# Mixer tail on the tensor engine (last attention transpose against the output projection) and the per-round level loads of the expert loop on the scalar and tensor engines

A Trainium2 kernel in raw Bass, reviewed for correctness before it was run.

## The reference

~~~python
import math
import jax, jax.numpy as jnp
from jax import lax
import numpy as np
D_MODEL = 1024
BATCH = 1
SEQ = 1024
DEPTH = 1
D_MIX = D_MODEL
D_ATTN = D_MIX // 2
D_POOL = D_MIX - D_ATTN
N_DIFF_HEADS = 4
DIFF_QK_DIM = D_ATTN // (2 * N_DIFF_HEADS)
DIFF_V_DIM = 2 * DIFF_QK_DIM
POOL_WINDOWS = (2, 4, 8, 16)
N_POOL_GROUPS = len(POOL_WINDOWS)
POOL_GROUP_DIM = D_POOL // N_POOL_GROUPS
D_IN_PROJ = 3 * D_ATTN + D_POOL
N_EXPERTS = 32
TOP_K = 4
D_FF = D_MODEL
SWIGLU_LIMIT = 7.0
SWIGLU_ALPHA = 1.702
Q_BLOCK = 128
MOE_BLOCK = 128
RMS_EPS = 1e-5
kernel_name = "hymba_style_diffattn_pool_moe_block"
def rmsnorm(x, g):
    xf = x.astype(jnp.float32)
    y = xf * lax.rsqrt(jnp.mean(xf * xf, axis=-1, keepdims=True) + RMS_EPS)
    return (y * g.astype(jnp.float32)).astype(x.dtype)
def diff_attention(q, k, v, lam, subln_g, lambda_init):
    B, S, H, _, DK = q.shape
    nb = S // Q_BLOCK
    qb = jnp.moveaxis(q.reshape(B, nb, Q_BLOCK, H, 2, DK), 1, 0)
    key_pos = jnp.arange(S)
    scale = DK ** -0.5
    def one_block(args):
        i, q_i = args
        q_pos = i * Q_BLOCK + jnp.arange(Q_BLOCK)
        s = jnp.einsum('bqhmd,bkhmd->bhmqk', q_i, k,
                       preferred_element_type=jnp.float32) * scale
        causal = key_pos[None, :] <= q_pos[:, None]
        s = jnp.where(causal, s, -jnp.inf)
        p = jax.nn.softmax(s, axis=-1)
        a = p[:, :, 0] - lam * p[:, :, 1]
        return jnp.einsum('bhqk,bkhd->bqhd', a.astype(v.dtype), v)
    o = lax.map(one_block, (jnp.arange(nb), qb))
    o = jnp.moveaxis(o, 0, 1).reshape(B, S, H, DIFF_V_DIM)
    o = rmsnorm(o, subln_g) * (1.0 - lambda_init)
    return o.reshape(B, S, H * DIFF_V_DIM)
def multiscale_pool(u, w_pool, b_pool, pool_scale):
    B, S, _ = u.shape
    uf = u.astype(jnp.float32).reshape(B, S, N_POOL_GROUPS, POOL_GROUP_DIM)
    csum = jnp.cumsum(uf, axis=1)
    pos1 = jnp.arange(1, S + 1)
    outs = []
    for g, w in enumerate(POOL_WINDOWS):
        c = csum[:, :, g]
        c_prev = jnp.pad(c, ((0, 0), (w, 0), (0, 0)))[:, :S]
        cnt = jnp.minimum(pos1, w).astype(jnp.float32)[None, :, None]
        outs.append((c - c_prev) / cnt - uf[:, :, g])
    z = jnp.stack(outs, axis=2).astype(u.dtype)
    y = jnp.einsum('bsgc,gcd->bsgd', z, w_pool) + b_pool
    return y.reshape(B, S, D_POOL) * pool_scale
def moe(h, router_w, router_b, w_gate, b_gate, w_up, b_up, w_down, b_down):
    T = h.shape[0]
    logits = (h @ router_w + router_b).astype(jnp.float32)
    top_vals, top_idx = lax.top_k(logits, TOP_K)
    gates = jax.nn.softmax(top_vals, axis=-1)
    A = T * TOP_K
    flat_e = top_idx.reshape(A)
    flat_tok = jnp.arange(A, dtype=jnp.int32) // TOP_K
    flat_g = gates.reshape(A)
    order = jnp.argsort(flat_e)
    sorted_e = flat_e[order]
    counts = jnp.bincount(flat_e, length=N_EXPERTS)
    padded = ((counts + MOE_BLOCK - 1) // MOE_BLOCK) * MOE_BLOCK
    group_start = jnp.cumsum(counts) - counts
    padded_end = jnp.cumsum(padded)
    padded_start = padded_end - padded
    dest = padded_start[sorted_e] + (jnp.arange(A) - group_start[sorted_e])
    n_blocks = (A + N_EXPERTS * (MOE_BLOCK - 1) + MOE_BLOCK - 1) // MOE_BLOCK
    P = n_blocks * MOE_BLOCK
    slot_tok = jnp.zeros((P,), jnp.int32).at[dest].set(flat_tok[order])
    slot_gate = jnp.zeros((P,), jnp.float32).at[dest].set(flat_g[order])
    block_expert = jnp.clip(
        jnp.searchsorted(padded_end, jnp.arange(n_blocks) * MOE_BLOCK, side='right'),
        0, N_EXPERTS - 1)
    def expert_block(args):
        e, tok, g = args
        xb = h[tok]
        gate = jnp.minimum(xb @ w_gate[e] + b_gate[e], SWIGLU_LIMIT)
        up = jnp.clip(xb @ w_up[e] + b_up[e], -SWIGLU_LIMIT, SWIGLU_LIMIT)
        act = gate * jax.nn.sigmoid(SWIGLU_ALPHA * gate) * (up + 1.0)
        y = act @ w_down[e] + b_down[e]
        return y * g.astype(y.dtype)[:, None]
    ys = lax.map(expert_block, (block_expert,
                                slot_tok.reshape(n_blocks, MOE_BLOCK),
                                slot_gate.reshape(n_blocks, MOE_BLOCK)))
    return jnp.zeros_like(h).at[slot_tok].add(ys.reshape(P, h.shape[1]))
def setup_inputs(seed: int = 0) -> dict:
    key = jax.random.key(seed)
    ks = jax.random.split(key, 24)
    f32 = jnp.float32
    L = DEPTH
    def nrm(k, shape, scale):
        return jax.random.normal(k, shape, f32) * scale
    return {
        "x": nrm(ks[0], (BATCH, SEQ, D_MODEL), 1.0),
        "norm1_g": 1.0 + nrm(ks[1], (L, D_MODEL), 0.02),
        "w_in": nrm(ks[2], (L, D_MODEL, D_IN_PROJ), D_MODEL ** -0.5),
        "lambda_q1": nrm(ks[3], (L, DIFF_QK_DIM), 0.1),
        "lambda_k1": nrm(ks[4], (L, DIFF_QK_DIM), 0.1),
        "lambda_q2": nrm(ks[5], (L, DIFF_QK_DIM), 0.1),
        "lambda_k2": nrm(ks[6], (L, DIFF_QK_DIM), 0.1),
        "subln_g": 1.0 + nrm(ks[7], (L, DIFF_V_DIM), 0.02),
        "w_pool": nrm(ks[8], (L, N_POOL_GROUPS, POOL_GROUP_DIM, POOL_GROUP_DIM), POOL_GROUP_DIM ** -0.5),
        "b_pool": nrm(ks[9], (L, N_POOL_GROUPS, POOL_GROUP_DIM), 0.01),
        "pool_scale": 1.0 + nrm(ks[10], (L, D_POOL), 0.02),
        "w_out": nrm(ks[11], (L, D_MIX, D_MODEL), D_MIX ** -0.5),
        "norm2_g": 1.0 + nrm(ks[12], (L, D_MODEL), 0.02),
        "router_w": nrm(ks[13], (L, D_MODEL, N_EXPERTS), D_MODEL ** -0.5),
        "router_b": nrm(ks[14], (L, N_EXPERTS), 0.01),
        "w_gate": nrm(ks[15], (L, N_EXPERTS, D_MODEL, D_FF), D_MODEL ** -0.5),
        "b_gate": nrm(ks[16], (L, N_EXPERTS, D_FF), 0.01),
        "w_up": nrm(ks[17], (L, N_EXPERTS, D_MODEL, D_FF), D_MODEL ** -0.5),
        "b_up": nrm(ks[18], (L, N_EXPERTS, D_FF), 0.01),
        "w_down": nrm(ks[19], (L, N_EXPERTS, D_FF, D_MODEL), D_FF ** -0.5),
        "b_down": nrm(ks[20], (L, N_EXPERTS, D_MODEL), 0.01),
        "final_g": 1.0 + nrm(ks[21], (D_MODEL,), 0.02),
    }
def reference(x, norm1_g, w_in, lambda_q1, lambda_k1, lambda_q2, lambda_k2, subln_g,
              w_pool, b_pool, pool_scale, w_out, norm2_g, router_w, router_b,
              w_gate, b_gate, w_up, b_up, w_down, b_down, final_g):
    B, S, D = x.shape
    for l in range(DEPTH):
        lambda_init = 0.8 - 0.6 * math.exp(-0.3 * l)
        lam = (jnp.exp(jnp.sum(lambda_q1[l].astype(jnp.float32) * lambda_k1[l].astype(jnp.float32)))
               - jnp.exp(jnp.sum(lambda_q2[l].astype(jnp.float32) * lambda_k2[l].astype(jnp.float32)))
               + lambda_init)
        h = rmsnorm(x, norm1_g[l])
        proj = h @ w_in[l]
        q, k, v, u = jnp.split(proj, [D_ATTN, 2 * D_ATTN, 3 * D_ATTN], axis=-1)
        q = q.reshape(B, S, N_DIFF_HEADS, 2, DIFF_QK_DIM)
        k = k.reshape(B, S, N_DIFF_HEADS, 2, DIFF_QK_DIM)
        v = v.reshape(B, S, N_DIFF_HEADS, DIFF_V_DIM)
        attn_out = diff_attention(q, k, v, lam, subln_g[l], lambda_init)
        pool_out = multiscale_pool(u, w_pool[l], b_pool[l], pool_scale[l])
        x = x + jnp.concatenate([attn_out, pool_out], axis=-1) @ w_out[l]
        h = rmsnorm(x, norm2_g[l])
        y = moe(h.reshape(B * S, D), router_w[l], router_b[l], w_gate[l], b_gate[l],
                w_up[l], b_up[l], w_down[l], b_down[l])
        x = x + y.reshape(B, S, D)
    return rmsnorm(x, final_g)
_drawn_inputs = setup_inputs
def setup_inputs(seed=0):
    import zlib
    import numpy as np
    out = dict(_drawn_inputs(seed))
    spreads = {}
    factors = {'lambda_q2': 34.365,
     'b_gate': 8.0,
     'b_up': 22.425,
     'b_down': 8.0,
     'final_g': 7.554,
     'b_pool': 2.893}
    for name, (base, spread) in spreads.items():
        noise = np.random.default_rng([zlib.crc32(name.encode()), seed]).standard_normal(out[name].shape)
        drawn = base * np.exp(spread * noise) if base else spread * noise
        out[name] = __import__('jax').numpy.asarray(drawn.astype(out[name].dtype))
    for name, factor in factors.items():
        out[name] = (out[name] * factor).astype(out[name].dtype)
    return out
~~~

## The kernel before

This version passed the check below.

Parts that the change does not touch are left out, as marked.

~~~python
import numpy as np
import concourse.bass as bass
import concourse.mybir as mybir
from concourse.alu_op_type import AluOpType as ALU
from contextlib import ExitStack
ACT = mybir.ActivationFunctionType
AX = mybir.AxisListType.X
F32, F32R, BF16, I32, U32 = mybir.dt.float32, mybir.dt.float32r, mybir.dt.bfloat16, mybir.dt.int32, mybir.dt.uint32
P = 128
S, D = 1024, 1024
TB, KC = S // P, D // P
D_ATTN, HEADS, DQK, DV = 512, 4, 64, 128
POOLS = 4
WMAX = 2 ** POOLS
LAMBDA_INIT = 0.8 - 0.6
EPS = 1e-5
E, TOPK = 32, 4
LIMIT, ALPHA = 7.0, 1.702
HALF = 512
SLOTS = 256
ITEMS = (S * TOPK + E * (SLOTS - 1)) // SLOTS
LEVELS = (64, 96, 112, 128, 144, 160, 192, 256)
ONE_HALF = sum(n <= P for n in LEVELS)
PAD = SLOTS
ROWS = S + PAD
GROUPS = 6
MASKED = -1e30
MAGIC = 0x5F3759DF
class Order:
# ... lines 30 to 34 left out
    def need(self):
        if isinstance(self.base, int) and not self.base + self.n:
            return
        self.eng.wait_ge(self.sem, self.base + self.n)
def bcast(ap, n):
    return ap.unsqueeze(2).broadcast_to([ap.shape[0], ap.shape[1], n])
def repeat(ap, n):
    return ap.unsqueeze(1).broadcast_to([ap.shape[0], n, ap.shape[1]])
def rsqrt_mean(eng, order, out, sums, tmp, n, extra=1.0):
    v, t, y = tmp[:, 0], tmp[:, 1], tmp[:, 2]
# ... lines 45 to 59 left out
def mixer(nc, d, keep, rows):
    with ExitStack() as ctx:
        sb = lambda name, shape, dt=F32: ctx.enter_context(nc.sbuf_tensor(name, shape, dt))
        sem = lambda name: ctx.enter_context(nc.semaphore(name))
        ps = ctx.enter_context(nc.psum_tensor("ps_mixer", [P, 8, HALF], F32))
# ... lines 65 to 109 left out
        scored, biased, exped, combined = sem("scored"), sem("biased"), sem("exped"), sem("combined")
        turned, turn_ev, o_done, o_out, o_norm, oT_done, mixed = (sem(n) for n in ("turned", "turn_ev", "o_done", "o_out", "o_norm", "oT_done", "mixed"))
        x1_ready, h2_ready, sq2, router_mm, router_ev = (sem(n) for n in ("x1_ready", "h2_ready", "sq2", "router_mm", "router_ev"))
        st = [sem(f"st{i}") for i in range(2 * TB)]
# ... lines 114 to 116 left out
        jobs += [("pool", g, q, "dve") for g in range(POOLS) for q in range(2)]
        first_out = len(jobs)
        jobs += [("out", b, n, "dve") for b in range(TB) for n in range(2)]
        jobs += [("norm2", q, k, "act" if k % 2 else "dve") for q in range(2) for k in range(KC)]
        tile_of = {"q": 0, "k": 1, "u": 2, "v": 3}
        def emptied(n):
            who = jobs[n][3]
            return who, sum(j[3] == who for j in jobs[:n + 1])
        units = [(i, h) for i in range(TB) for h in range(HEADS)]
        turns = [sum(-(-(i + 1) // 4) for i, h in units[:u]) for u in range(len(units) + 1)]
        with nc.Block() as block:
            @block.sync
# ... lines 129 to 184 left out
            def _(act):
# ... lines 186 to 200 left out
                def empty(n):
                    what, a, b, who = jobs[n]
                    if who != "act":
                        return
                    act.wait_ge(job_done, n + 1)
                    bank = ps[:, n % 8, :]
# ... lines 207 to 219 left out
                    ins.then_inc(ev["act"], 1)
                for n in range(first_out):
                    empty(n)
                def exps(step):
# ... lines 224 to 240 left out
                def mix(i):
                    act.wait_ge(oT_done, i + 1)
                    act.activation(mixT[:, 0:HEADS, i * P:(i + 1) * P], ps[:, 6 + i % 2, :].rearrange(
                        "p (h t) -> p h t", h=HEADS), ACT.Copy, scale=g_sub).then_inc(mixed, 1)
                exps(0)
                exps(1)
                for u, (i, h) in enumerate(units):
                    if u + 1 < len(units):
                        exps(2 * u + 2)
                        exps(2 * u + 3)
# ... lines 251 to 254 left out
                for b in range(TB):
# ... lines 256 to 258 left out
                    act.activation(junk, x[:, b, :], ACT.Square, accum_out=ss[:, b:b + 1]).then_inc(sq2, 1)
                for n in range(first_out, len(jobs)):
                    empty(n)
            @block.vector
            def _(dve):
# ... lines 264 to 291 left out
                def empty(n):
                    what, a, b, who = jobs[n]
                    if who != "dve":
                        return
                    dve.wait_ge(job_done, n + 1)
                    bank = ps[:, n % 8, :]
# ... lines 298 to 311 left out
                    elif what == "out":
                        xs = x[:, a, b * HALF:(b + 1) * HALF]
                        dve.tensor_tensor(xs, bank, xs, ALU.add).then_inc(x1_ready, 1)
                        return
                    else:
                        ins = dve.tensor_copy(h2T[:, b, a * HALF:(a + 1) * HALF], bank)
                    ins.then_inc(ev["dve"], 1)
                for n in range(first_out - 8):
                    empty(n)
                dve.wait_ge(ev["act"], emptied(39)[1])
                dve.wait_ge(ev["dve"], emptied(38)[1])
                for g in range(POOLS):
# ... lines 324 to 336 left out
                    dve.scalar_tensor_tensor(uT[:, g, WMAX:S], src[:, WMAX:S], 1.0 / 2 ** (g + 1), uT[:, g, WMAX:S],
                                             ALU.mult, ALU.subtract).then_inc(pooled, 1)
                for n in range(first_out - 8, first_out):
                    empty(n)
                def bias(step):
# ... lines 342 to 373 left out
                for u, (i, h) in enumerate(units):
                    combine(u)
                    if u + 1 < len(units):
                        bias(2 * u + 2)
                        bias(2 * u + 3)
                    if h == 1 and i >= 1:
                        take_out(i - 1)
                take_out(TB - 1)
                for n in range(first_out, first_out + 16):
                    empty(n)
                dve.wait_ge(g2_in, 16)
                for half in range(2):
# ... lines 386 to 389 left out
                    for b in range(4 * half, 4 * half + 4):
                        dve.scalar_tensor_tensor(xn[:, b, :], x[:, b, :], rstd[:, b:b + 1], g2[:, :], ALU.mult,
                                                 ALU.mult).then_inc(h2_ready, 1)
                for n in range(first_out + 16, len(jobs)):
                    empty(n)
                dve.wait_ge(router_mm, 1)
# ... lines 396 to 400 left out
            def _(pe):
# ... lines 402 to 405 left out
                def bank_for(n):
                    if n >= 8 and n != first_out:
                        if jobs[n - 8][0] == "out":
                            pe.wait_ge(x1_ready, n - 8 - first_out + 1)
                        elif n - 8 < first_out <= n:
                            pass
                        else:
                            who, count = emptied_no_out(n - 8)
                            pe.wait_ge(ev[who], count)
                    return ps[:, n % 8, :]
                def emptied_no_out(n):
                    who = jobs[n][3]
                    return who, sum(j[3] == who and j[0] != "out" for j in jobs[:n + 1])
                for n in range(first_out):
                    what, a, b, _ = jobs[n]
                    if what in tile_of and (a, b) == (0, 0):
# ... lines 422 to 441 left out
                    ins.then_inc(job_done, 1)
                pe.wait_ge(ev["dve"], emptied_no_out(first_out - 1)[1])
                pe.wait_ge(ev["act"], sum(j[3] == "act" for j in jobs[:first_out]))
                def scores(step):
                    u, m = divmod(step, 2)
# ... lines 447 to 450 left out
                    for c in range(0, (i + 1) * P, HALF):
                        w = min(HALF, (i + 1) * P - c)
                        ins = pe.matmul(ps[:, 2 * m + c // HALF, 0:w], qkT[part, 0, h, i * P:(i + 1) * P],
                                        qkT[part, 1, h, c:c + w], start=True, stop=True)
                    ins.then_inc(scored, 1)
                def turn_out(i):
                    pe.wait_ge(o_norm, i + 1)
                    for h in range(HEADS):
                        ins = pe.transpose(ps[:, 6 + i % 2, h * P:(h + 1) * P], ot[:, h * P:(h + 1) * P], ident[:, :])
                    ins.then_inc(oT_done, 1)
                def turn(u):
                    i, h = units[u]
                    pe.wait_ge(combined, u + 1)
                    for t in range(0, i + 1, 4):
                        tb = turns[u] + t // 4
                        if tb >= 2:
                            pe.wait_ge(turn_ev, tb - 1)
                        for k in range(t, min(t + 4, i + 1)):
                            ins = pe.transpose(ps[:, 4 + tb % 2, (k - t) * P:(k - t + 1) * P],
                                               comb[:, u % 2, k * P:(k + 1) * P], ident[:, :])
                        ins.then_inc(turned, 1)
                def values(u):
                    i, h = units[u]
                    pe.wait_ge(turn_ev, turns[u + 1])
                    if h == 0 and i >= 2:
                        pe.wait_ge(mixed, i - 1)
                    for k in range(i + 1):
                        ins = pe.matmul(ps[:, 6 + i % 2, h * P:(h + 1) * P], combT[u % 2][:, k, :], v[:, k, h * P:(h + 1) * P],
                                        start=k == 0, stop=k == i)
                    if h == HEADS - 1:
                        ins.then_inc(o_done, 1)
                scores(0)
                scores(1)
                for u, (i, h) in enumerate(units):
                    if u + 1 < len(units):
                        scores(2 * u + 2)
                        scores(2 * u + 3)
                    turn(u)
                    if h == HEADS - 1 and i >= 1:
                        turn_out(i - 1)
                    if u:
                        values(u - 1)
                values(len(units) - 1)
                turn_out(TB - 1)
                pe.wait_ge(mixed, TB)
                pe.wait_ge(w_in[4], 16)
                pe.wait_ge(w_in[5], 16)
                for n in range(first_out, len(jobs)):
                    what, a, b, _ = jobs[n]
                    bank = bank_for(n)
                    if what == "out":
                        for k in range(KC):
                            ins = pe.matmul(bank, mixT[:, k, a * P:(a + 1) * P], ring[:, b, k, :], start=k == 0, stop=k == KC - 1)
                    else:
                        pe.wait_ge(h2_ready, 4 * a + 4)
                        for t in range(4):
                            ins = pe.transpose(bank[:, t * P:(t + 1) * P], xn[:, 4 * a + t, b * P:(b + 1) * P], ident[:, :])
                    ins.then_inc(job_done, 1)
                pe.wait_ge(ev["dve"], emptied_no_out(len(jobs) - 2)[1])
                pe.wait_ge(ev["act"], emptied_no_out(len(jobs) - 1)[1])
                pe.wait_ge(rw_in, 16)
                for b in range(TB):
                    for k in range(KC):
                        ins = pe.matmul(ps[:, 0, b * E:(b + 1) * E], h2T[:, k, b * P:(b + 1) * P], rw[:, k, :],
                                        start=k == 0, stop=k == KC - 1)
                ins.then_inc(router_mm, 1)
def routing(nc, d, keep, rows, r):
    with ExitStack() as ctx:
        sb = lambda name, shape, dt=F32: ctx.enter_context(nc.sbuf_tensor(name, shape, dt))
        sem = lambda name: ctx.enter_context(nc.semaphore(name))
        ps = ctx.enter_context(nc.psum_tensor("ps_routing", [P, 4, HALF], F32))
        tri, ones = sb("tri", [P, P]), sb("ones", [P, P])
        iota_i, iota_e = sb("iota_i", [P, SLOTS], I32), sb("iota_e", [P, E])
        small_i, small = sb("small_i", [P, 4 + 2 * TB], I32), sb("small", [P, 4])
        bias_rows = sb("bias_rows", [E, 3, D])
        top, where = sb("top", [P, TB, 8]), sb("where", [P, TB, 8], U32)
        where_f, gates = sb("where_f", [P, TB, 8]), sb("gates", [P, TB, TOPK])
        total = sb("total", [P, TB])
        hit, member = sb("hit", [P, TB, E]), sb("member", [P, TB, E])
        gate = sb("gate_f32", [P, TB, E])
        off = sb("off", [P, TB + 1, E])
        blocks, ends, starts = sb("blocks", [P, E]), sb("ends", [P, E]), sb("starts", [P, E])
        ones_e, hit_e, prod = sb("ones_e", [P, E]), sb("hit_e", [P, E]), sb("prod", [P, E])
        item = sb("item", [P, 8])
        meta_i = sb("meta_i", [P, 4], I32)
        made, biases_in, topped, exped = sem("made"), sem("biases_in"), sem("topped"), sem("exped_g")
        order_s, member_ready, rank_mm, bias_mm, meta_ready = (sem(n) for n in ("order_r", "member_ready", "rank_mm", "bias_mm", "meta_ready"))
        meta_st, meta_ld = sem("meta_st"), sem("meta_ld")
        with nc.Block() as block:
            @block.gpsimd
            def _(pool):
                pool.memset(tri[:, :], 1.0).then_inc(made, 1)
                pool.memset(ones[:, :], 1.0).then_inc(made, 1)
# ... lines 544 to 550 left out
                pool.memset(small_i[:, 3:4], 0).then_inc(made, 1)
                pool.memset(r.meta[:, :, :], 0).then_inc(made, 1)
                pool.wait_ge(made, 10)
                pool.affine_select(out=tri[:, :], in_=tri[:, :], compare_op=ALU.is_ge, fill=0.0, base=-1,
                                   pattern=[[1, P]], channel_multiplier=-1).then_inc(made, 1)
            @block.sync
            def _(sp):
# ... lines 558 to 560 left out
                with nc.allow_non_contiguous_dma("a column becomes a row"):
                    sp.dma_start(rows.meta.rearrange("a p -> p a"), meta_i[:, 0:3]).then_inc(meta_st, 16)
                sp.wait_ge(meta_st, 16)
                sp.dma_start(r.meta[0:1, :, 1:1 + P], rows.meta.rearrange("(o a) p -> o a p", o=1)).then_inc(meta_ld, 16)
                sp.wait_ge(meta_ld, 16)
            @block.scalar
# ... lines 567 to 583 left out
            def _(dve):
# ... lines 585 to 674 left out
                o.did(dve.tensor_scalar(item[:, 5:6], item[:, 4:5], 0.0, None, ALU.is_gt))
                for n in LEVELS[:-1]:
                    o.need()
                    o.did(dve.scalar_tensor_tensor(item[:, 5:6], item[:, 4:5], float(n), item[:, 5:6], ALU.is_gt, ALU.add))
# ... lines 679 to 681 left out
                o.did(dve.tensor_copy(meta_i[:, 0:1], item[:, 5:6]))
                o.did(dve.tensor_copy(meta_i[:, 1:2], item[:, 6:7]))
                o.did(dve.tensor_copy(meta_i[:, 2:3], ends[:, E - 1:E]))
                o.need()
                dve.sem_inc(meta_ready, 1)
                dve.wait_ge(bias_mm, 1)
                o.did(dve.tensor_copy(r.bias[:, 0:2].rearrange("p i m e -> p (i m e)"), ps[:, 2, :]))
                o.did(dve.tensor_copy(r.bias[:, 2].rearrange("p m e -> p (m e)"), ps[:, 3, 0:KC * E]))
                o.need()
def experts(nc, d, keep, rows, r):
    with ExitStack() as ctx:
        sb = lambda name, shape, dt=F32: ctx.enter_context(nc.sbuf_tensor(name, shape, dt))
        sem = lambda name: ctx.enter_context(nc.semaphore(name))
        ps = ctx.enter_context(nc.psum_tensor("ps_experts", [P, 8, HALF], F32))
        w = [sb(f"w_tile{g}", [P, KC, HALF]) for g in range(GROUPS)]
        onehot = sb("onehot", [P, TB, SLOTS], BF16)
        slot_col = sb("slot_col", [P, TB])
        tab_next, tab_now, tab_last = (sb(n, [P, 4], I32) for n in ("tab_next", "tab_now", "tab_last"))
        found, idx_f = sb("found", [P, 2, 6]), sb("idx_f", [P, 4, 2])
        bias = sb("bias_now", [P, 3, KC])
        xg = sb("xg", [P, 2, D])
        xT = sb("xT", [P, KC, SLOTS])
        gt, ut, sg = (sb(n, [P, 4, SLOTS]) for n in ("gt", "ut", "sg"))
        aT = sb("aT", [P, KC, SLOTS])
        yT = sb("yT", [P, KC, SLOTS])
        y = sb("y", [P, 2, D])
        pair = [ps[:, 2 * i:2 * i + 2, :].rearrange("p a (b n) -> p (a b) n", n=SLOTS) for i in range(3)]
        PAIR = (0, 1, 2, 0, 2, 1)
        side = 6
        def pair_free_at(j, g):
            before = [h for h in range(-GROUPS, g) if PAIR[h % GROUPS] == PAIR[g]][-1]
            return j * GROUPS + before + 4
        def turn_bank(q):
            return ps[:, (side, side + 1, 2, 3)[q], :].rearrange("p (a n) -> p a n", a=2)
        w_ready = [sem(f"w_ready{g}") for g in range(GROUPS)]
        onehot_ready, idx_mm, idx_ready = sem("onehot_ready"), sem("idx_mm"), sem("idx_ready")
        gathered, scattered, rows_out = sem("gathered"), sem("scattered"), sem("rows_out")
        xT_mm, xT_ready, group_done, pair_free = sem("xT_mm"), sem("xT_ready"), sem("group_done"), sem("pair_free")
        g_ready, sg_ready, a_ready = sem("g_ready"), sem("sg_ready"), sem("a_ready")
        back_mm, y_ready, tab_ready, order_s, passed = sem("back_mm"), sem("y_ready"), sem("tab_ready"), sem("order_e"), sem("passed")
        def level(eng, n):
            return eng.value_load(r.meta[0:1, 0, bass.ds(n, 1)] if not isinstance(n, int) else r.meta[0:1, 0, n:n + 1],
                                  min_val=0, max_val=len(LEVELS))
        def expert(eng, n):
            return eng.value_load(r.meta[0:1, 1, bass.ds(n, 1)] if not isinstance(n, int) else r.meta[0:1, 1, n:n + 1],
                                  min_val=0, max_val=E - 1)
        def at_level(eng, lv, body, lo=1, hi=len(LEVELS)):
            if lo == hi:
                body(LEVELS[lo - 1])
                return
            mid = (lo + hi) // 2
            with eng.If(lv > mid):
                at_level(eng, lv, body, mid + 1, hi)
            with eng.Else():
                at_level(eng, lv, body, lo, mid)
        def halves(eng, lv, body):
            with eng.If(lv > ONE_HALF):
                body(2)
            with eng.Else():
                body(1)
        def rounds(eng, body):
            last = eng.value_load(r.meta[0:1, 2, 1:2], min_val=1, max_val=ITEMS)
            with eng.Fori(0, ITEMS + 1) as j:
                with eng.If(j <= last):
                    body(j)
                    eng.sem_inc(passed, 1)
        def hold(eng, s, value):
            eng.wait_ge(s, value)
            eng.sem_inc(passed, 1)
        sources = [(d["w_gate"], 0), (d["w_up"], 0), (d["w_gate"], 1), (d["w_up"], 1), (d["w_down"], 0), (d["w_down"], 1)]
        with nc.Block() as block:
            @block.sync
            def _(sp):
                def load(e, g):
                    src, c = sources[g]
                    at = src[0, bass.ds(e, 1), :, c * HALF:(c + 1) * HALF].rearrange("o (k p) n -> p (o k) n", p=P)
                    sp.dma_start(w[g][:, :, :], at).then_inc(w_ready[g], 16)
                e0 = expert(sp, 1)
                for g in range(GROUPS):
                    if g == 2:
                        sp.wait_ge(gathered, 32)
                    load(e0, g)
                def body(j):
                    lv, e = level(sp, j + 2), expert(sp, j + 2)
                    with sp.If(lv > 0):
                        for g in range(GROUPS):
                            sp.wait_ge(group_done, j * GROUPS + g + 1)
# ... lines 769 to 771 left out
            def _(pool):
                def gather(j, n_halves):
                    for h in range(n_halves):
                        pool.indirect_dma_start(out=xg[:, h, :], out_offset=None, in_=rows.h2[:, :],
                                                in_offset=bass.IndirectOffsetOnAxis(ap=tab_next[:, h:h + 1].bitcast(U32), axis=0)
                                                ).then_inc(gathered, 32 // n_halves)
                def scatter(j, n_halves):
                    for h in range(n_halves):
                        hold(pool, y_ready, j * 2 + h + 1)
                        pool.indirect_dma_start(out=rows.x1[:, :],
                                                out_offset=bass.IndirectOffsetOnAxis(ap=tab_last[:, h:h + 1].bitcast(U32), axis=0),
                                                in_=y[:, h, :], in_offset=None, compute_op=ALU.add
                                                ).then_inc(scattered, 32 // n_halves)
                pool.sem_inc(rows_out, 1)
                hold(pool, idx_ready, 1)
                halves(pool, level(pool, 1), lambda nh: gather(-1, nh))
                def body(j):
                    last_lv, next_lv = level(pool, j), level(pool, j + 2)
                    with pool.If(next_lv > 0):
                        hold(pool, idx_ready, j + 2)
                        hold(pool, xT_mm, j * 4 + 4)
                        halves(pool, next_lv, lambda nh: gather(j, nh))
                    with pool.If(last_lv > 0):
                        hold(pool, tab_ready, j + 1)
                        halves(pool, last_lv, lambda nh: scatter(j, nh))
                        hold(pool, scattered, j * 32)
                    pool.sem_inc(rows_out, 1)
                rounds(pool, body)
            @block.scalar
            def _(act):
                act.sem_inc(y_ready, 2)
                def turn_in(j, nh):
                    for q in range(4):
                        act.wait_ge(xT_mm, (j + 1) * 4 + q + 1)
                        act.copy(xT[:, 2 * q:2 * q + 2, 0:nh * P], turn_bank(q)[:, :, 0:nh * P]).then_inc(xT_ready, 1)
                def sigmoid(j, nh, c):
                    act.wait_ge(g_ready, j * 2 + c + 1)
                    act.activation(sg[:, :, 0:nh * P], gt[:, :, 0:nh * P], ACT.Sigmoid, scale=ALPHA).then_inc(sg_ready, 1)
                def back(j, h, count):
                    act.wait_ge(tab_ready, j + 1)
                    act.wait_ge(back_mm, j * 2 + h + 1)
                    act.wait_ge(rows_out, j + 1)
                    act.activation(y[:, h, :].rearrange("p (a n) -> p a n", a=2), ps[:, side:side + 2, :], ACT.Copy,
                                   scale=tab_last[:, 2 + h:3 + h].bitcast(F32)).then_inc(y_ready, count)
                halves(act, level(act, 1), lambda nh: turn_in(-1, nh))
                def body(j):
                    last_lv, lv, next_lv = level(act, j), level(act, j + 1), level(act, j + 2)
                    with act.If(lv > 0):
                        halves(act, lv, lambda nh: sigmoid(j, nh, 0))
                    with act.If(last_lv > 0):
                        with act.If(last_lv > ONE_HALF):
                            back(j, 0, 1)
                        with act.Else():
                            back(j, 0, 2)
                    with act.If(lv > 0):
                        halves(act, lv, lambda nh: sigmoid(j, nh, 1))
                    with act.If(last_lv > ONE_HALF):
                        back(j, 1, 1)
                    with act.If(next_lv > 0):
                        halves(act, next_lv, lambda nh: turn_in(j, nh))
                rounds(act, body)
            @block.vector
            def _(dve):
                dve.sem_inc(pair_free, 3)
                STEPS = 3 + 11 + 6 + 2 + 2
                o = Order(dve, order_s)
                def match(j):
                    e = expert(dve, j + 2)
                    o.did(dve.tensor_copy(slot_col[:, :], r.slot[:, :, bass.ds(e, 1)].rearrange("p b o -> p (b o)")))
                    o.did(dve.tensor_copy(r.tok_gate[:, :, 2:5], r.gate[:, :, :, bass.ds(e, 1)].rearrange("p b c o -> p b (c o)")))
                    step = 0.0 if isinstance(j, int) else float(SLOTS)
                    o.did(dve.tensor_scalar(r.iota[:, :], r.iota[:, :], step, None, ALU.add))
                    o.need()
                    for b in range(TB):
                        o.did(dve.tensor_scalar(onehot[:, b, :], r.iota[:, :], slot_col[:, b:b + 1], None, ALU.is_equal))
                    o.need()
                    dve.sem_inc(onehot_ready, 1)
                def table(j):
                    token, empty, gate_sum = idx_f[:, 0], idx_f[:, 1], idx_f[:, 2]
                    dve.wait_ge(idx_mm, j + 2)
                    o.did(dve.tensor_copy(found[:, :, :].rearrange("p h c -> p (h c)"), ps[:, side, 0:12]))
                    o.need()
                    o.did(dve.tensor_tensor(token, found[:, :, 0], found[:, :, 1], ALU.add))
                    o.did(dve.tensor_tensor(gate_sum, found[:, :, 2], found[:, :, 3], ALU.add))
                    o.need()
                    o.did(dve.tensor_scalar(empty, token, 0.0, None, ALU.is_equal))
                    o.did(dve.tensor_tensor(tab_next[:, 2:4].bitcast(F32), gate_sum, found[:, :, 4], ALU.add))
                    o.need()
                    o.did(dve.tensor_tensor(empty, empty, r.pad[:, :], ALU.mult))
                    o.need()
# ... lines 862 to 891 left out
                def body(j):
                    lv, next_lv = level(dve, j + 1), level(dve, j + 2)
                    e = expert(dve, j + 1)
                    def restart(at):
# ... lines 896 to 901 left out
                    o.did(dve.tensor_copy(bias[:, :, :].rearrange("p i m -> p (i m)"),
                                          r.bias[:, :, :, bass.ds(e, 1)].rearrange("p i m o -> p (i m o)")))
                    o.need()
                    dve.sem_inc(tab_ready, 1)
                    with dve.If(next_lv > 0):
                        match(j)
                        table(j)
                    with dve.Else():
                        dve.sem_inc(order_s, 11 + 6)
                    def item(n):
# ... lines 912 to 917 left out
                        assert o.n == STEPS
                    with dve.If(lv > 0):
                        at_level(dve, lv, item)
                rounds(dve, body)
            @block.tensor
            def _(pe):
# ... lines 924 to 937 left out
                    pe.wait_ge(onehot_ready, j + 2)
                    for h in range(2):
                        for b in range(TB):
                            ins = pe.matmul(ps[:, side, 6 * h:6 * h + 6], onehot[:, b, h * P:(h + 1) * P], r.tok_gate[:, b, :],
                                            start=b == 0, stop=b == TB - 1)
                    ins.then_inc(idx_mm, 1)
                def turn_in(j, nh):
                    hold(pe, gathered, (j + 2) * 32)
                    if isinstance(j, int):
                        hold(pe, idx_ready, j + 2)
                    else:
                        hold(pe, y_ready, j * 2 + 2)
                        hold(pe, pair_free, j * GROUPS + 5)
                    for q in range(4):
                        for a in range(2):
                            for h in range(nh):
                                k = 2 * q + a
                                ins = pe.transpose(turn_bank(q)[:, a, h * P:(h + 1) * P], xg[:, h, k * P:(k + 1) * P],
                                                   keep.ident[:, :])
                        ins.then_inc(xT_mm, 1)
                def back(j, h, count):
                    for k in range(KC):
                        ins = pe.transpose(ps[:, side + k // 4, (k % 4) * P:(k % 4 + 1) * P], yT[:, k, h * P:(h + 1) * P],
                                           keep.ident[:, :])
                    ins.then_inc(back_mm, count)
                def back_first(j, last_lv, next_lv):
                    with pe.If(last_lv > 0):
                        hold(pe, pair_free, j * GROUPS + 3)
                        hold(pe, y_ready, j * 2)
                        with pe.If(next_lv > 0):
                            hold(pe, idx_ready, j + 2)
                        with pe.If(last_lv > ONE_HALF):
                            back(j, 0, 1)
                        with pe.Else():
                            back(j, 0, 2)
                def back_second(j, last_lv):
                    with pe.If(last_lv > ONE_HALF):
                        hold(pe, y_ready, j * 2 + 1)
                        back(j, 1, 1)
                pe.sem_inc(back_mm, 2)
                index(-1)
                halves(pe, level(pe, 1), lambda nh: turn_in(-1, nh))
                def body(j):
                    last_lv, lv, next_lv = level(pe, j), level(pe, j + 1), level(pe, j + 2)
                    def item(n):
                        pe.wait_ge(xT_ready, j * 4 + 4)
                        product(j, 0, n, xT)
                        with pe.If(next_lv > 0):
                            index(j)
                        product(j, 1, n, xT)
                        back_first(j, last_lv, next_lv)
                        product(j, 2, n, xT)
                        back_second(j, last_lv)
                        product(j, 3, n, xT)
                        with pe.If(next_lv > 0):
                            halves(pe, next_lv, lambda nh: turn_in(j, nh))
                        product(j, 4, n, aT)
                        with pe.If(next_lv > 0):
                            hold(pe, xT_ready, j * 4 + 8)
                        product(j, 5, n, aT)
                    with pe.If(lv > 0):
                        at_level(pe, lv, item)
                    with pe.Else():
                        back_first(j, last_lv, next_lv)
                        back_second(j, last_lv)
                rounds(pe, body)
def final(nc, d, keep, rows, out):
    with ExitStack() as ctx:
        sb = lambda name, shape, dt=F32: ctx.enter_context(nc.sbuf_tensor(name, shape, dt))
        sem = lambda name: ctx.enter_context(nc.semaphore(name))
        x2, y2, g = sb("x2", [P, TB, D]), sb("y2", [P, TB, D]), sb("g_final", [P, D])
        junk, ss, rstd, tmp = sb("junk_f", [P, D]), sb("ss_f", [P, TB]), sb("rstd_f", [P, TB]), sb("tmp_f", [P, 3, TB])
        x_in, st = [sem(f"xf_in{b}") for b in range(TB)], [sem(f"out_st{b}") for b in range(TB)]
        g_in, squares, ready, order_s = sem("gf_in"), sem("squares_f"), sem("ready_f"), sem("order_f")
        with nc.Block() as block:
            @block.sync
            def _(sp):
                for b in range(TB):
                    sp.dma_start(x2[:, b, :], rows.x1[b * P:(b + 1) * P, :]).then_inc(x_in[b], 16)
                for b in range(TB):
                    sp.wait_ge(ready, b + 1)
                    sp.dma_start(out[0, b * P:(b + 1) * P, :], y2[:, b, :]).then_inc(st[b], 16)
                for b in range(TB):
                    sp.wait_ge(st[b], 16)
            @block.scalar
            def _(act):
                act.dma_start(g[:, :], d["final_g"].partition_broadcast(P)).then_inc(g_in, 16)
# ... lines 1025 to 1041 left out
class Rows:
    def __init__(self, nc):
        self.x1 = nc.dram_tensor("x1_rows", (ROWS, D), F32, kind="Internal").ap()
        self.h2 = nc.dram_tensor("h2_rows", (ROWS, D), F32, kind="Internal").ap()
        self.meta = nc.dram_tensor("meta_rows", (3, P), I32, kind="Internal").ap()
# ... lines 1047 to 1050 left out
class Routes:
    def __init__(self, sb):
# ... lines 1053 to 1057 left out
        self.tok_gate = sb("tok_gate", [P, TB, 6], BF16)
        self.meta = sb("meta", [1, 3, P + 1], I32)
def build(nc, d, out):
    rows = Rows(nc)
    with ExitStack() as ctx:
        sb = lambda name, shape, dt=F32: ctx.enter_context(nc.sbuf_tensor(name, shape, dt))
# ... lines 1064 to 1069 left out
INPUTS = ["x", "norm1_g", "w_in", "lambda_q1", "lambda_k1", "lambda_q2", "lambda_k2", "subln_g", "w_pool", "b_pool",
          "pool_scale", "w_out", "norm2_g", "router_w", "router_b", "w_gate", "b_gate", "w_up", "b_up", "w_down",
          "b_down", "final_g"]
def kernel(**inputs):
# ... lines 1074 to 1077 left out
    for name in INPUTS:
        a = np.ascontiguousarray(inputs[name])
        arrays["in_" + name] = a
        d[name] = nc.dram_tensor("in_" + name, a.shape, mybir.dt.from_np(a.dtype), kind="ExternalInput").ap()
    out = nc.dram_tensor("out", (1, S, D), F32, kind="ExternalOutput").ap()
    build(nc, d, out)
    r = run_bass_kernel_spmd(nc, [arrays], core_ids=[0])
    return r.results[0]["out"]
~~~

## The change

The last block's attention output must be normalised before it can be transposed, so the tensor engine would sit idle before the output projection. The version starts the projection on the first two token blocks, which are already mixed, and does the last transpose just before the fifth output job. In the expert loop, the scalar and tensor engines now fetch the three neighbouring levels of a round with one multi-value load instead of three single loads. Both edits aim to shorten waits without changing any result.

~~~diff
--- before.py
+++ after.py
@@ -490,14 +490,16 @@
                         turn_out(i - 1)
                     if u:
                         values(u - 1)
                 values(len(units) - 1)
-                turn_out(TB - 1)
-                pe.wait_ge(mixed, TB)
+                pe.wait_ge(mixed, TB - 1)
                 pe.wait_ge(w_in[4], 16)
                 pe.wait_ge(w_in[5], 16)
                 for n in range(first_out, len(jobs)):
                     what, a, b, _ = jobs[n]
+                    if n == first_out + 4:
+                        turn_out(TB - 1)
+                        pe.wait_ge(mixed, TB)
                     bank = bank_for(n)
                     if what == "out":
                         for k in range(KC):
                             ins = pe.matmul(bank, mixT[:, k, a * P:(a + 1) * P], ring[:, b, k, :], start=k == 0, stop=k == KC - 1)
@@ -721,8 +723,11 @@
         back_mm, y_ready, tab_ready, order_s, passed = sem("back_mm"), sem("y_ready"), sem("tab_ready"), sem("order_e"), sem("passed")
         def level(eng, n):
             return eng.value_load(r.meta[0:1, 0, bass.ds(n, 1)] if not isinstance(n, int) else r.meta[0:1, 0, n:n + 1],
                                   min_val=0, max_val=len(LEVELS))
+        def levels(eng, j):
+            return nc.values_load_multi_w_load_instructions(r.meta[0:1, 0, bass.ds(j, 3)], [eng.engine], min_val=0,
+                                                            max_val=len(LEVELS))[1]
         def expert(eng, n):
             return eng.value_load(r.meta[0:1, 1, bass.ds(n, 1)] if not isinstance(n, int) else r.meta[0:1, 1, n:n + 1],
                                   min_val=0, max_val=E - 1)
         def at_level(eng, lv, body, lo=1, hi=len(LEVELS)):
@@ -814,9 +819,9 @@
                     act.activation(y[:, h, :].rearrange("p (a n) -> p a n", a=2), ps[:, side:side + 2, :], ACT.Copy,
                                    scale=tab_last[:, 2 + h:3 + h].bitcast(F32)).then_inc(y_ready, count)
                 halves(act, level(act, 1), lambda nh: turn_in(-1, nh))
                 def body(j):
-                    last_lv, lv, next_lv = level(act, j), level(act, j + 1), level(act, j + 2)
+                    last_lv, lv, next_lv = levels(act, j)
                     with act.If(lv > 0):
                         halves(act, lv, lambda nh: sigmoid(j, nh, 0))
                     with act.If(last_lv > 0):
                         with act.If(last_lv > ONE_HALF):
@@ -977,9 +982,9 @@
                 pe.sem_inc(back_mm, 2)
                 index(-1)
                 halves(pe, level(pe, 1), lambda nh: turn_in(-1, nh))
                 def body(j):
-                    last_lv, lv, next_lv = level(pe, j), level(pe, j + 1), level(pe, j + 2)
+                    last_lv, lv, next_lv = levels(pe, j)
                     def item(n):
                         pe.wait_ge(xT_ready, j * 4 + 4)
                         product(j, 0, n, xT)
                         with pe.If(next_lv > 0):
~~~

## The check

The check is the build for the chip, then a run in the instruction-level simulator with its race detector on. The run must end, and the outputs must be finite and agree with the reference within bounds. The ways it can end:

A. it passes
B. a data race: two accesses to the same memory (SBUF, PSUM or DRAM) that nothing orders, a PSUM bank conflict among them
C. a semaphore race: a wait that different increments can meet, or an increment or clear that is not ordered with a wait and can change what the wait sees
D. deadlock or hang: instructions wait on each other for ever, whether the build finds the cycle, the simulator stops, or the run times out
E. NaN or inf turns up in an output or on the way
F. wrong values: finite, but they differ from the reference by more than the check allows
G. a read of memory that was never written or still holds another tile's data, or an access out of bounds
H. the build refuses the kernel: no space, an operand or instruction that the hardware rules do not allow, or a check of the builder such as low-precision accumulation
I. the chip stops the program with an error

## The review, before the run

**PSUM banks in the mixer tail.** Output jobs use `ps[:, n % 8, :]`. The visible counts (`emptied(39)` closing the u jobs, `first_out - 8` opening the pool jobs) fit 16 + 32 + 8 jobs. That makes `first_out` 56, and jobs 56 to 59 take banks 0 to 3. `bank_for` adds no wait for jobs 56 to 63, so earlier waits must cover each bank.

- Banks 0 to 3 last held scores. `turn(31)` ran `pe.wait_ge(combined, u + 1)` with value 32. Combining the last unit needs both of its exponentials, which need the biased scores, so every score read is behind that wait. The order no longer rests on `mixed` reaching 8.
- Banks 4 and 5 held transposed probabilities. `values(31)` waited for `turn_ev` at `turns[32]`, the full count, before job 60 or 61 can write.
- Bank 6 was last read by `mix(6)`. `pe.wait_ge(mixed, TB - 1)` asks for 7, which is exactly `mix(0)` to `mix(6)`. The vector engine's read of bank 6 is behind `o_norm` 7, taken in `turn_out(6)`.
- Bank 7 holds block 7's values until `take_out(7)`. `turn_out(7)` waits for `o_norm` 8 before overwriting, and `pe.wait_ge(mixed, TB)` follows it, so job 63 cannot touch the bank before `mix(7)` has read it.

While jobs 56 to 59 fill banks 0 to 3, the vector engine reads only bank 7, then drains finished banks after `job_done`. The Trainium skill's PSUM page makes a collision a matter of bank and quadrant, so the overlapping work is on different banks. Each output group closes before the transposes start, so no accumulation group is split.

**SBUF operands.** Jobs 56 to 59 are blocks 0 and 1, and read only columns 0 to 255 of `mixT`. `mix(7)` writes columns 896 to 1023. Blocks 2 to 6 were also complete at `mixed` 7. The pool half of `mixT` was covered by the `ev["dve"]` wait before attention. `ring` slots 0 and 1 are covered by `w_in[4]` and `w_in[5]`. The drains write `x`, a separate name.

**Deadlock.** The vector engine runs `take_out(TB - 1)` before any output drain, and that needs `o_done` 8, signalled in `values(31)`. The scalar engine's `mix(7)` needs `oT_done` 8, signalled after four projection jobs that need neither engine. Job 64 is the first to wait for `x1_ready`, by which time the vector engine is free to drain. Increment totals do not change: `mixed` and `oT_done` each reach 8, and `job_done` still rises in job order.

**Level loads.** `r.meta[0:1, 0, bass.ds(j, 3)]` gives columns j, j+1 and j+2 of row 0, the same three in the same order as `last_lv, lv, next_lv`. `ITEMS` is 12256 // 256 = 47, so j is at most 47 and the last column is 49 of 129. The table is zeroed across all its columns and then filled in routing, and is only read in the expert block. The bounds 0 to 8 are unchanged. Each engine loads into its own registers by passing `[eng.engine]`, so no value crosses engines. Three values per round are live, as before.

**Least trusted place.** `nc.values_load_multi_w_load_instructions` is new here. It must accept a list of engines, a run-time slice of three elements, and return the load instructions first and the values second. A misuse would most likely be refused at build. The name, the `[1]` and the three-way unpacking agree with that reading, and the old single load already used a run-time slice on these engines.

**Numerics.** Operands, order within each accumulation and dtypes are unchanged.

A 82%, B 4%, C 1%, D 2%, E 0.5%, F 1.5%, G 1%, H 7%, I 1%.

Forecast: A

## The result

The version passed the check.

## Which parts matter

Each of these was run through the same check:

- the change without its part at lines 494 to 495 (from `turn_out(TB - 1)`) of the kernel before: passed the check
- the change without its part at lines 500 to 500 (from `bank = bank_for(n)`) of the kernel before: failed with a data race ("PsumBankConflict: PSUM bank conflict (core 0): PE WRITE(ps_mixer) and the earlier DVE READ(ps_mixer) both use PSUM bank 7, partitions 0-31, and nothing orders them: the earlier instruction is DVE instruction #438 and engine PE is only synchronized with DVE instructions through #437. Two engines may not access one 2048-byte PSUM bank within the same 32-partition quadrant at the same time, reads included and whether or not their bytes overlap (here partitions 0-127 on DVE and 0-127 on PE): the bank is one single-ported RAM per partition and the hardware do")

## Why

The riskiest place is PSUM bank 7 in the mixer tail. Output jobs write `ps[:, n % 8, :]`. With `first_out` at 56, as the visible job counts indicate, the job at `first_out + 7` takes bank 7. That bank holds block 7's values, which the vector engine reads in `take_out(TB - 1)`. It then holds the transposes that the scalar engine reads in `mix(7)`.

`bank_for` gives no protection for these first eight output jobs. The job at `first_out` skips the test, and the next seven fall into `elif n - 8 < first_out <= n: pass`. Two waits in the inserted block do the ordering. `turn_out(TB - 1)` begins with `pe.wait_ge(o_norm, i + 1)`, a wait for 8, which puts the tensor engine behind the vector engine's read. `pe.wait_ge(mixed, TB)` then puts it behind the scalar engine's read.

The run without the inserted block decides this. It kept the weaker `pe.wait_ge(mixed, TB - 1)` and never called `turn_out(7)`. The detector reported a tensor-engine write against an earlier vector-engine read of bank 7, with the tensor engine synchronised one vector instruction short. In that variant no printed wait asks for `o_norm` 8. `mix(7)` would also wait for an eighth `oT_done` that never comes, but the bank conflict was reported first.

The other banks are ordered before the first output job.
- Banks 0 to 3 held scores. `pe.wait_ge(combined, u + 1)` in the last `turn` asks for 32, behind the last use of the scores.
- Banks 4 and 5 held transposed probabilities. The last `values` waits for `turn_ev` at `turns[32]`, the full count.
- Bank 6 was last read by `mix(6)`, which `pe.wait_ge(mixed, TB - 1)` covers. Its next writer, the job at `first_out + 6`, also comes after the inserted `mixed` wait for 8.

The four jobs that moved ahead of the last transpose read only blocks 0 and 1 of `mixT`. Those were already covered by `pe.wait_ge(mixed, i - 1)` inside `values`, which asked for 6 when block 7 began. The new wait for `TB - 1` is therefore stricter than these four jobs need. Blocks up to 7 are read later, behind `mixed` 8.

The insertion point has a limit. At `first_out + 8` the job on bank 7 would already have been issued without the `o_norm` wait; by these lines that is the same conflict (not run).

The run that kept the old early lines and also had the inserted block passed. There block 7 is transposed twice. The second transpose writes bank 7 after `mixed` has reached 8, `oT_done` ends one higher, and no visible wait depends on that surplus. So the check passes with the transpose in the early place, in the later place, or in both.

No cycle arises. The vector engine runs `take_out(TB - 1)` before it drains any output job, and the first `x1_ready` wait is at `first_out + 8`, past the inserted block.

The level loads read columns `j` to `j + 2` of row 0, in the order in which they are unpacked. `ITEMS` is 47, so `j` reaches at most 47 and the last column is 49 of 129. A slice starting at `j + 1` would have shifted every level by one (not run). No run separates this edit from the tail edit, and the body of the helper is not printed. The pass shows that it builds, runs and gives acceptable results here, not how the helper works.

## On a chip

The pass says nothing about whether either edit saves time on a chip; nothing shown measures it. The bank ordering matters there too: the Trainium skill's PSUM page says the hardware neither arbitrates nor stalls on a collision but reports an error and can return wrong data.

## The review in hindsight

The forecast of A was right. The deciding step was the one on bank 7: "`turn_out(7)` waits for `o_norm` 8 before overwriting, and `pe.wait_ge(mixed, TB)` follows it". The run without the inserted block failed on exactly that bank, against the vector-engine read that the `o_norm` wait covers.

The step on bank 6 was also right: `pe.wait_ge(mixed, TB - 1)` covers `mix(6)`. That wait is not the sole cover, since the first output job on bank 6 is `first_out + 6`, after the inserted wait for `TB`.

Putting most of the doubt on `nc.values_load_multi_w_load_instructions` was fair, because its body is not printed; the build accepted it.

## What to carry to other kernels

When a step is moved later past work that reuses PSUM banks, list every wait that the step carried and find the first later instruction that relied on it. Here the transpose step carried the tensor-engine wait that orders the last vector-engine read of bank 7 before the output job on that bank, and leaving out the inserted block gave a bank conflict. Check also whether the helper that hands out banks adds any wait in the first pass over them; where it adds none, the step's waits, or others as strong, must stay ahead of the first write to the bank they guard.
